# A change to a kernel

A Trainium2 kernel in raw Bass. Each change is traced through the code before it is run; then its result is given, and at the end why.

## The inputs

From the reference program:

~~~python
D_MODEL = 1024
BATCH = 1
SEQ = 1024
DEPTH = 1
GRID_W = 64
CTX_LEN = 256
D_MIX = D_MODEL
RET_DIM = 64
RET_WIDTH = D_MIX // 2
RET_HEADS = RET_WIDTH // RET_DIM
RWKV_DIM = 64
RWKV_WIDTH = D_MIX - RET_WIDTH
RWKV_HEADS = RWKV_WIDTH // RWKV_DIM
DECAY_LORA = 64
ICLR_LORA = 64
GATE_LORA = 128
CHUNK = 128
CONV_W = 3
N_EXPERTS = 16
EC_CAPACITY = 2
D_EXPERT = D_MODEL
ROPE_BASE = 10000.0
NORM_EPS = 1e-6
RWKV_GN_EPS = 64e-5
RET_COLS = 5 * RET_WIDTH
RWKV_SPLITS = (RWKV_WIDTH, RWKV_WIDTH, RWKV_WIDTH, DECAY_LORA, DECAY_LORA, ICLR_LORA, GATE_LORA, GATE_LORA)
RWKV_COLS = sum(RWKV_SPLITS)
D_IN = RET_COLS + RWKV_COLS
CHUNK_2 = 64
Q_BLOCK = 128
MAX_STREAM_OFFSET = 65536
LRU_WIDTH = D_MODEL
LRU_BLOCKS = 8
CONV_WIDTH = 4
LRU_C = 8.0
ATTN_HEADS = 8
ATTN_HEAD_DIM = D_MODEL // (2 * ATTN_HEADS)
ATTN_V_DIM = 2 * ATTN_HEAD_DIM
ATTN_QK_WIDTH = ATTN_HEADS * 2 * ATTN_HEAD_DIM
ATTN_WIDTH = ATTN_HEADS * ATTN_V_DIM
ROPE_THETA = 500000.0
MEM_TOKENS = 256
TOP_K = 2
def setup_inputs(seed=0):
    out = dict(first_inputs(seed))
    for name, value in second_inputs(seed + 1).items():
        if name != "x":
            out[name + "_2"] = value
    return out
def setup_inputs(seed=0):
    import zlib
    import numpy as np
    out = dict(_drawn_inputs(seed))
    spreads = {}
    factors = {'lru_ba_2': 24.692,
     'lru_bx_2': 8.0,
     'q_norm_2': 3.174,
     'k_norm_2': 3.111,
     'lambda_q1_2': 8.0,
     'lambda_k1_2': 8.0,
     'subln_2': 3.581,
     'norm_cx_2': 6.627,
     'norm_mem_2': 5.928,
     'cq_norm_2': 8.0,
     'ck_norm_2': 8.0,
     'b_group_2': 30.192,
     'b_router_2': 37.12,
     'lambda_q2_2': 8.0,
     'lambda_k2_2': 8.0,
     'norm_ffn_2': 8.0}
    for name, (base, spread) in spreads.items():
        noise = np.random.default_rng([zlib.crc32(name.encode()), seed]).standard_normal(out[name].shape)
        drawn = base * np.exp(spread * noise) if base else spread * noise
        out[name] = __import__('jax').numpy.asarray(drawn.astype(out[name].dtype))
    for name, factor in factors.items():
        out[name] = (out[name] * factor).astype(out[name].dtype)
    return out
~~~

## The kernel

This version passes the check below. Parts that the changes do not touch are left out, as marked.

~~~python
import math
from contextlib import ExitStack
import numpy as np
import concourse.bass as bass
from concourse import mybir
F32 = mybir.dt.float32
F32R = mybir.dt.float32r
I32 = mybir.dt.int32
U32 = mybir.dt.uint32
ALU = mybir.AluOpType
ACT = mybir.ActivationFunctionType
AX_X = mybir.AxisListType.X
ds = bass.ds
P = 128
BANK = 512
# ... lines 16 to 18 left out
TC = 256
TT = T + TC
NT, NTC = T // P, TC // P
# ... lines 22 to 24 left out
RW = 512
PAIRS = RW // P
GN_EPS = 64e-5
D_IN = 5 * RW + 3 * RW + 64 * 3 + 128 * 2
# ... lines 29 to 35 left out
GROUPS, EPG = 4, 8
# ... lines 37 to 44 left out
CONST, CW = fill(0, [("ident", 128), ("pair", 128), ("pairx", 128), ("ones", 128), ("lower", 128),
# ... lines 46 to 53 left out
class Stage:
# ... lines 55 to 59 left out
    def sb(self, name, shape, dt=F32):
        return self.ctx.enter_context(self.nc.sbuf_tensor(f"{self.name}_{name}", shape, dt))
# ... lines 62 to 81 left out
def opening(nc, bank, cst, w_mod, b_mod, cvec, gains, tables, sc, ctx, x, hT):
    COLT = 4
    PIECE = COLT * BANK
    R = 6
    N = NTC + NT
    with Stage(nc, "opening") as st:
# ... lines 88 to 95 left out
        w_in, x_in = [st.sem(f"w_in{i}") for i in range(R)], [st.sem(f"x_in{i}") for i in range(N)]
# ... lines 97 to 99 left out
        ev = [st.sem("ev_act"), st.sem("ev_dve")]
# ... lines 101 to 103 left out
        with nc.Block() as block:
# ... lines 105 to 144 left out
            def evacuate(eng, e, i):
# ... lines 146 to 150 left out
                for j in range(4):
                    k = 4 * e + j
                    dst, src, gk, sk = hT[:, k, t], b[:, j * P:(j + 1) * P], gs[:, 1, k, r:r + 1], gs[:, 0, k, r:r + 1]
# ... lines 154 to 211 left out
def norm_T(nc, bank, name, cst, x, ntok, actT, at, gcol=None, scol=None, gvec=None, svec=None,
# ... lines 213 to 216 left out
    with Stage(nc, name) as st:
# ... lines 218 to 223 left out
        g_in, ssq, ms, root, rstd, scaled, stored = (st.sem(s) for s in
                                                     ("g_in", "ssq", "ms", "root", "rstd", "scaled", "stored"))
        tr, ev = st.sem("transposed"), [st.sem("ev_act"), st.sem("ev_dve")]
# ... lines 227 to 230 left out
        with nc.Block() as block:
# ... lines 232 to 250 left out
            def evacuate(eng, e, i):
# ... lines 252 to 255 left out
                if by_rows:
                    dst, src = actT[:, 4 * e:4 * e + 4, t], b[:, :].rearrange("p (k t) -> p k t", k=4)
# ... lines 258 to 260 left out
                for j in range(4):
                    k = 4 * e + j
                    dst, src, g = actT[:, k, t], b[:, j * P:(j + 1) * P], gcol[:, k:k + 1]
# ... lines 264 to 310 left out
            def _(pe):
                for i in range(n):
                    pe.wait_ge(scaled, per * (i + 1))
                    if i >= 2:
                        pe.wait_ge(ev[0], 4 * (i - 1))
                        pe.wait_ge(ev[1], 4 * (i - 1))
                    for k in range(KD):
                        ins = nc.tensor.transpose(bank[2 * (i % 2) + k // 4][:, (k % 4) * P:(k % 4 + 1) * P],
# ... lines 319 to 324 stand in the diff
    PIECES = len(ROWS) * KD
    def __init__(self, w_mod, b_mod, gains, sc, one, mod):
        self.w_mod, self.b_mod, self.gains, self.sc, self.one, self.mod = w_mod, b_mod, gains, sc, one, mod
    def column(self, v):
# ... lines 329 to 341 stand in the diff
        hi, lo = split or (st.sb("hi", [P, KD, tok], F32R), st.sb("lo", [P, KD, tok], F32R))
        ob = st.sb("out", [P, 2, tok])
        hi_ready, lo_ready, x_hi, x_lo = (st.sem(n) for n in ("hi_ready", "lo_ready", "x_hi", "x_lo"))
        w_in = [st.sem("w_in0"), st.sem("w_in1")]
        mm = [st.sem("mm_act"), st.sem("mm_dve")]
        ev = [st.sem("ev_act"), st.sem("ev_dve")]
        stored = [st.sem("stored0"), st.sem("stored1")]
# ... lines 349 to 353 left out
        with nc.Block() as block:
            @block.sync
            def _(sp):
                def load(g):
                    n = sum(size[g])
                    sp.dma_start(raw[:, g % 2, :, 0:n], w[:, g * GW + col0:g * GW + col0 + n].rearrange("(k p) n -> p k n", p=P))\
                        .then_inc(w_in[g % 2], 16)
# ... lines 361 to 371 left out
                if later is not None:
                    sp.wait_ge(x_lo, KD)
                    for v, (dst_row, gain) in enumerate(later.ROWS):
                        c = later.column(v)
                        sp.dma_start(row(6, v), later.b_mod[0:1, c:c + D]).then_inc(row_in, 16)
                        if gain is not None:
                            sp.dma_start(row(7, v), later.gains[0:1, gain, :]).then_inc(row_in, 16)
                    sp.wait_ge(row_in, 16 * 7)
                    for p in range(later.RING):
                        load_piece(p)
                for g in range(G):
                    if g + 2 < G:
                        sp.wait_ge(hi_ready, g + 1)
# ... lines 385 to 392 stand in the diff
                        for v, (dst_row, gain) in enumerate(later.ROWS):
                            if g == later.turn(v):
                                sp.wait_ge(row_out, v + 1)
                                sp.dma_start(later.mod[dst_row:dst_row + 1, :], row(6 if gain is None else 7, v)).then_inc(row_stored, 16)
                if later is not None:
                    sp.wait_ge(row_stored, 16 * len(later.ROWS))
                for e in range(2):
                    sp.wait_ge(stored[e], 16 * G)
            @block.tensor
            def _(pe):
                def sums(v):
                    pe.wait_ge(piece_done, KD * (v + 1))
                    for j in range(2):
                        last = nc.tensor.matmul(bank[6 + j][32 * v:32 * v + 1, :], later.one,
                                                actT[:, 4 + v % 2, j * BANK:(j + 1) * BANK], start=True, stop=True)
                    last.then_inc(sum_mm, 1)
                for g in range(G):
                    for v in range(0 if later is None else len(later.ROWS)):
                        if g == later.turn(v):
                            sums(v)
# ... lines 413 to 421 stand in the diff
                                w_hi, w_lo = (wt[:, g % 2, i, k, e * P:e * P + width] for i in range(2))
                                x_h, x_l = hi[:, k, a:a + n], lo[:, k, a:a + n]
                                for i, (l, r) in enumerate(((w_hi, x_h), (w_lo, x_h), (w_hi, x_l))):
                                    ins = nc.tensor.matmul(bank[e * nch + c][0:width, 0:n], l, r,
                                                           start=(k == 0 and i == 0), stop=(k == KD - 1 and i == 2))
                            ins.then_inc(mm[e], 1)
            def drain(eng, e, g):
# ... lines 429 to 436 stand in the diff
            @block.scalar
            def _(act):
                def leading(g):
# ... lines 440 to 446 stand in the diff
                for k in range(0 if split is not None else KD):
                    nc.scalar.activation(hi[:, k, :], actT[:, k, :], ACT.Copy).then_inc(x_hi, 1)
# ... lines 449 to 451 left out
                for g in range(G):
                    drain(act, 0, g)
                    if g + 2 < G:
                        leading(g + 2)
            @block.vector
            def _(dve):
                def rest(g):
# ... lines 459 to 465 stand in the diff
                    if p >= later.PIECES:
                        return
                    v, k = p // KD, p % KD
                    dve.wait_ge(piece_in[p % later.RING], 16 * (p // later.RING + 1))
# ... lines 470 to 521 left out
def retention(nc, bank, cst, tabs, uT, lT):
    NB = TT // P
    H = 64
    with Stage(nc, "ret") as st:
# ... lines 526 to 536 left out
        S = st.sb("S", [P, 2, 2, NB, H])
# ... lines 538 to 550 left out
        half = [slice(0, H), slice(H, 2 * H)]
        tr_bank, sc_bank, y_bank = bank[0:2], bank[2:4], bank[4:6]
        st_bank, bc_bank = bank[6], [bank[7], bank[6]]
        def tok(j):
            return slice(j * P, (j + 1) * P)
        with nc.Block() as block:
            @block.sync
            def _(sp):
                def load(p):
                    b = p % 2
                    if p >= 2:
# ... lines 562 to 568 stand in the diff
                        sp.dma_start(din[:, b, :, d, :], tabs["din"][d, 2 * p:2 * p + 2].rearrange("h j i -> j h i"))\
                            .then_inc(pair_in[b], 16)
                    for t, n in ((qd, "qd"), (kd, "kd")):
                        sp.dma_start(t[:, b], tabs[n][:, p].rearrange("d p t -> p d t")).then_inc(pair_in[b], 16)
                    sp.dma_start(cd[:, b], tabs["cdec"][p]).then_inc(pair_in[b], 16)
                def load_gates(p):
                    if p >= 2:
                        sp.wait_ge(s["lat_ready"], p - 1)
                    for d in range(2):
                        sp.dma_start(g[:, p % 2, d, :], uT[p * P + (3 + d) * RW:p * P + (3 + d) * RW + P, LAT]).then_inc(g_in[p % 2], 16)
# ... lines 579 to 759 left out
            def _(dve):
# ... lines 761 to 783 left out
                def scan(p):
# ... lines 785 to 787 left out
                    for i in range(1, NB - 1):
                        for d in range(2):
                            o = ORDER[d]
                            before = kvm[:, o[0], d, :] if i == 1 else S[:, p % 2, d, o[i], :]
# ... lines 792 to 850 left out
def rwkv_prepare(nc, bank, cst, col, tabs, x, uT, prim, vT, wcol, bonus, gate):
    U0 = 5 * RW
    L0 = U0 + 3 * RW
    NBK = TT // P
    PARTS = [(0, TC), (TC, BANK), (TC + BANK, BANK)]
    NP = len(PARTS)
    UNITS = PAIRS * NP
    STEPS = UNITS + NP
    R = 4
# ... lines 860 to 864 left out
    with Stage(nc, "prep") as st:
# ... lines 866 to 883 left out
        rin_in, lora_in = [st.sem(f"rin_in{c}") for c in range(NP)], [st.sem(f"lora_in{n}") for n in range(4)]
# ... lines 885 to 889 left out
        LORAS = ((wl, P, 0), (al, HD, 128), (gl[:, 0, :], P, 192), (gl[:, 1, :], P, 320))
# ... lines 891 to 893 left out
        def blocks(n):
            p, c, a, m = unit(n)
            return slice(p * NBK + a // P, p * NBK + (a + m) // P)
        def latent(n):
            return n % NP > 0
        def lat(n):
# ... lines 900 to 909 stand in the diff
        with nc.Block() as block:
            @block.sync
            def _(sp):
                def load_unit(n):
# ... lines 914 to 920 stand in the diff
                        r0 = U0 + 2 * RW + p * P + HD * (1 - h)
                        sp.dma_start(rin[HD * h:HD * h + HD, c, 2, o:o + hi - lo], uT[r0:r0 + HD, lo:hi]).then_inc(rin_in[c], 16)
                def store_unit(n):
                    p, c, a, m = unit(n)
                    b = blocks(n)
                    sp.wait_ge(s["ring_ev"], ring_at["v", n] + 1)
                    sp.dma_start(vT[b].rearrange("b c t -> c b t"), u[:, n % R, 2, 0:m].rearrange("p (b t) -> p b t", t=P))\
                        .then_inc(v_out[n % R], 16)
                    for done, src, at in ((s["o0"], ex[:, n % 2, 2], (0, 2)), (s["o2"], xo[:, n % 2], (4, 5)),
                                          (s["o3"], ex[:, n % 2, 1], (6, 7)), (s["o1"], ex[:, n % 2, 0], (1, 3))):
                        sp.wait_ge(done, n + 1)
                        for d in range(2):
                            sp.dma_start(prim[b, at[d]].rearrange("b c t -> c b t"), src[:, d, 0:m].rearrange("p (b t) -> p b t", t=P))\
                                .then_inc(p_out[n % 2], 16)
                    if latent(n):
                        t = slice(a - TC, a - TC + m)
                        sp.wait_ge(s["ring_ev"], ring_at["b", n] + 1)
                        sp.dma_start(gate[:, p * P:(p + 1) * P, t].rearrange("d c t -> c d t"), gt[:, 0:2, 0:m]).then_inc(g_out, 16)
                        sp.wait_ge(s["bonus"], lat(n + 1))
# ... lines 940 to 942 left out
                    load_unit(n)
                for n in range(STEPS):
# ... lines 945 to 951 stand in the diff
                for k in range(2):
                    sp.wait_ge(p_out[k], 16 * 8 * (UNITS // 2))
                sp.wait_ge(b_out, 16 * lat(UNITS))
                sp.wait_ge(g_out, 16 * lat(UNITS))
            @block.gpsimd
            def _(pool):
                def diagonals(p):
                    for k, nm in enumerate(("conv_r", "conv_k", "conv_v")):
# ... lines 960 to 975 left out
                for n in range(UNITS):
# ... lines 977 to 983 left out
                    if c == 0 and p + 2 < PAIRS:
                        pool.wait_ge(s["ring_mm"], ring_at["r", NP * p + NP - 1] + 1)
                        diagonals(p + 2)
            @block.tensor
            def _(pe):
                def place(key):
                    i = ring_at[key]
                    if i >= 3:
                        pe.wait_ge(s["ring_ev"], i - 2)
# ... lines 993 to 1004 stand in the diff
                        ins.then_inc(s["ring_mm"], 1)
                def lora(n):
# ... lines 1007 to 1068 left out
            def _(act):
                for n in range(4):
# ... lines 1071 to 1074 left out
                    act.dma_start(lraw[0:rows, at + TC + 3:at + TC + 3 + T], uT[r0:r0 + rows, TC:TT]).then_inc(lora_in[n], 16)
# ... lines 1076 to 1084 left out
                def taken(key):
                    act.wait_ge(s["ring_mm"], ring_at[key] + 1)
                    return ring[ring_at[key] % 3]
                def conv_out(n, which):
                    p, c, a, m = unit(n)
                    if which == "k" and n >= R:
                        act.wait_ge(s["o1"], n - R + 1)
                        act.wait_ge(s["bonus"], lat(n - R + 1))
                        act.wait_ge(v_out[n % R], 16 * (n // R))
                    o = taken((which, n))
                    if which == "k":
                        if n:
                            act.wait_ge(s["sel_mm"], n)
                        nc.scalar.activation(sqk[:, 0:m], o[:, 0:m], ACT.Square, scale=pc(p, "k_k")).then_inc(s["squared"], 1)
                    nc.scalar.activation(u[:, n % R, STREAM[which], 0:m], o[:, 0:m], ACT.Copy).then_inc(s["ring_ev"], 1)
# ... lines 1100 to 1127 left out
                def gate_out(n):
                    m = unit(n)[3]
                    for d in range(2):
                        o = taken(("fb"[d], n))
                        if d == 0 and lat(n):
                            act.wait_ge(g_out, 16 * lat(n))
                        nc.scalar.activation(gt[:, d, 0:m], o[:, 0:m], ACT.Copy).then_inc(s["ring_ev"], 1)
# ... lines 1135 to 1137 left out
                for i in range(STEPS):
# ... lines 1139 to 1141 left out
                    if i < UNITS:
                        conv_out(i, "k")
                        conv_out(i, "v")
# ... lines 1145 to 1151 stand in the diff
                        nc.scalar.activation(gl[:, :, :], gl[:, :, :], ACT.Tanh, scale=0.5).then_inc(s["gl_tanh"], 1)
                    if 0 <= n + 1 < UNITS:
                        affine(n + 1)
                    if n >= 0 and latent(n):
                        gate_out(n)
            @block.vector
            def _(dve):
# ... lines 1159 to 1161 left out
                def lora_conv(n, done):
                    dst, rows, _ = LORAS[n]
# ... lines 1164 to 1207 left out
                def results(n):
                    p, c, a, m = unit(n)
                    e, un = ex[:, n % 2], u[:, n % R]
                    def both(one):
                        return one.unsqueeze(1).to_broadcast([P, 2, m])
                    dve.wait_ge(s["exps"], 3 * n + 1)
                    nc.vector.scalar_tensor_tensor(e[:, 2, :, 0:m], e[:, 2, :, 0:m], -2.0, both(kk[:, 0:m]), ALU.mult, ALU.mult)\
                        .then_inc(s["o0"], 1)
                    dve.wait_ge(s["exps"], 3 * n + 2)
                    dve.wait_ge(s["b"], n + 1)
                    nc.vector.tensor_tensor(xo[:, n % 2, :, 0:m], e[:, 1, :, 0:m], both(th[:, n % R, 2, 0:m]), ALU.mult).then_inc(s["o2"], 1)
# ... lines 1219 to 1225 stand in the diff
                            dve.wait_ge(b_out, 16 * lat(n))
                        nc.vector.tensor_tensor(gt[:, 2, 0:m], mid[:, 0:m], un[:, 2, 0:m], ALU.mult).then_inc(s["bonus"], 1)
# ... lines 1228 to 1242 left out
def rwkv_chunks(nc, bank, cst, tabs, prim, vT, wcol, mt, nn, re, yi):
    NBK = TT // P
    NL = len(LEVELS)
    Q = PAIRS * NBK
    R = 4
    H = CH
    with Stage(nc, "chunks") as st:
        pr = st.sb("pr", [P, R, 8, P])
        vt = st.sb("vt", [P, R, P])
# ... lines 1252 to 1257 left out
        Y0 = st.sb("Y0", [P, R, 2, 2, 2, H])
        T1 = st.sb("T1", [P, 2, 2, H])
# ... lines 1260 to 1266 stand in the diff
        idc = cst[:, CONST["idc"]:CONST["idc"] + H]
# ... lines 1268 to 1301 stand in the diff
                    if used:
                        pool.wait_ge(s["ta_mm"], q * 2 - 6)
# ... lines 1304 to 1308 left out
                with pool.Fori(0, Q // R - 1) as it:
# ... lines 1310 to 1312 left out
            def _(pe):
                def after(sem, value):
                    pe.wait_ge(s[sem], value)
# ... lines 1316 to 1362 left out
                def ta(q, j, d):
# ... lines 1364 to 1368 left out
                    ins.then_inc(s["ta_mm"], 1)
                def results(q, j, d):
                    o = d * H
                    def out_a(h, c):
                        nc.tensor.matmul(Cb[c][half[h], o:o + H], TT_[half[c], d, h, 0, :], LL[half[c], j, h, d, 0, 1, :],
                                         start=True, stop=True)
                    def out_v(h, c):
                        nc.tensor.matmul(Cb[c][half[1 - h], P + o:P + o + H], TT_[half[c], d, h, 1, :], LL[half[c], j, h, d, 0, 1, :],
                                         start=True, stop=False)
# ... lines 1378 to 1383 stand in the diff
                def states(q, j, d):
                    o = 2 * P + d * H
                    last = []
                    def to_m(h, c):
                        nc.tensor.matmul(Cb[c][half[h], o:o + H], TT_[half[c], d, h, 0, :], rows[half[c], j, d, 0, half[h]],
                                         start=True, stop=True)
                    def to_n(h, c):
                        nc.tensor.matmul(Cb[c][half[h], P + o:P + o + H], rows[half[c], j, d, 0, half[h]], TT_[half[c], d, h, 1, :],
# ... lines 1392 to 1400 left out
                def step(q, j, levels, pre, post, evac):
# ... lines 1402 to 1446 left out
                    def turn():
                        if pre:
                            if post:
                                after("ta_ev", q * 2)
                            rows_T(q + 1, jn)
                    def out0():
# ... lines 1453 to 1459 stand in the diff
                            states(q - 1, jp, 0)
                    def out1():
                        if post:
                            after("ta_ev", q * 2)
# ... lines 1464 to 1467 left out
                    def loaded():
                        if pre:
                            pe.wait_ge(s_in[jn], in_count(q + 1, jn))
# ... lines 1471 to 1486 left out
            def _(act):
                def copy(dst, src, sem):
                    nc.scalar.activation(dst, src, ACT.Copy).then_inc(s[sem], 1)
# ... lines 1490 to 1498 left out
                def lakv(q, j):
                    for h in range(2):
                        act.wait_ge(s["lakv_mm"], q * 2 + (h + 1))
                        copy(Y0[:, j, :, h, 1, :], Gb[h][:, 0:P].rearrange("p (d t) -> p d t", d=2), "lakv_ev")
                def t1(q, l):
                    for g in range(2):
                        act.wait_ge(s["t1_mm"], q * 10 + (2 * l + g + 1))
                        copy(T1[:, g].rearrange("p h t -> p (h t)"), Lb[g][:, 0:P], "t1_ev")
                def ta(q, d):
# ... lines 1508 to 1517 stand in the diff
                def step(q, j, levels, pre, post, evac):
                    jn, je = (j + 1) % R, (j - 2) % R
# ... lines 1520 to 1545 left out
            def _(dve):
# ... lines 1547 to 1560 left out
                def pp(q, j, l):
                    for g in range(2):
                        dve.wait_ge(s["p_mm"], q * 10 + (2 * l + g + 1))
                        c = slice(0, H) if l < NL - 1 else slice(H, 2 * H)
                        nc.vector.copy_predicated(X[:, j, g, :, c], msk[:, g, 1 + l, :, c],
                                                  Lb[g][:, P:3 * P].rearrange("p (h t) -> p h t", h=2)[:, :, c])\
                            .then_inc(s["x_ev"], 1)
                    if l < NL - 1:
                        for g in range(2):
                            dve.wait_ge(s["x_ev"], q * 10 + (2 * l + g + 1))
# ... lines 1571 to 1580 stand in the diff
                    jn, je = (j + 1) % R, (j - 2) % R
                    if evac:
                        out(q - 2, je)
# ... lines 1584 to 1595 left out
def rwkv_states(nc, bank, wcol, mt, nn, re, yi, y):
    NBK = TT // P
    H = CH
    with Stage(nc, "states") as st:
        S = st.sb("S", [P, 2, 2, PAIRS, H])
# ... lines 1601 to 1603 left out
        p_mm, s_ready, y_mm, y_ev, y_ready = (st.sem(x) for x in ("p_mm", "s_ready", "y_mm", "y_ev", "y_ready"))
# ... lines 1605 to 1608 left out
        half = [slice(0, H), slice(H, 2 * H)]
# ... lines 1610 to 1680 left out
def rwkv_combine(nc, bank, cst, tabs, y, bonus, gate, lT):
    with Stage(nc, "comb") as st:
# ... lines 1683 to 1694 left out
        def tok(j):
# ... lines 1696 to 1806 left out
def rwkv(nc, bank, cst, col, tabs, x, uT, scratch, lT, upto=9):
    NBK = TT // P
    Q = PAIRS * NBK
    prim, vT = scratch("prim", Q, 8, P, P), scratch("vT", Q, P, P)
    bonus, gate = scratch("bonus", RW, T), scratch("gate", 2, RW, T)
    re, yi = scratch("re", 2, P, Q, P), scratch("yi", 2, P, Q, P)
    hold = ExitStack()
    with hold:
# ... lines 1815 to 1819 left out
        with nc.sbuf_tensor("y", [P, 2, PAIRS, T], F32) as y:
            rwkv_states(nc, bank, wcol, mt, nn, re, yi, y)
            rwkv_combine(nc, bank, cst, tabs, y, bonus, gate, lT)
def gemm_rows(nc, bank, name, cst, actT, K, w, x, out, hT, grow=None, exchanged=(), h_col=None, h_rows=None, h_out=None, parts=None):
    KK = K // P
    per = 1 if h_rows is None else len(h_rows)
    with Stage(nc, name) as st:
# ... lines 1827 to 1834 left out
        w_in, g_in, x_in = [st.sem(f"w_in{r}") for r in range(4)], st.sem("g_in"), [st.sem(f"x_in{i}") for i in range(4)]
        mm, ssq, ms, root, rstd, scaled, out_ready = (st.sem(n) for n in
                                                      ("mm", "ssq", "ms", "root", "rstd", "scaled", "out_ready"))
        stored = [st.sem(f"stored{i}") for i in range(4)]
# ... lines 1839 to 1843 left out
        ev, h_stored = ([st.sem(f"{n}{i}") for i in range(2)] for n in ("ev", "h_stored"))
# ... lines 1845 to 1849 left out
                def load(k):
                    if k >= 4:
                        sp.wait_ge(w_lo, k - 3)
                    if k in exchanged:
                        for h in range(2):
                            sp.dma_start(room[64 * h:64 * h + 64, k % 4, :],
                                         w[k * P + 64 * (1 - h):k * P + 64 * (1 - h) + 64, :]).then_inc(w_in[k % 4], 16)
                    else:
                        sp.dma_start(room[:, k % 4, :], w[k * P:(k + 1) * P, :]).then_inc(w_in[k % 4], 16)
# ... lines 1859 to 2041 left out
        g_in, h_in, ssq, ms, root, rstd, scaled, added, hsq, hms, hroot, hrstd, normed, tr, hi_ready, lo_ready, stored = (
            st.sem(n) for n in ("g_in", "h_in", "ssq", "ms", "root", "rstd", "scaled", "added", "hsq", "hms", "hroot", "hrstd",
                                "normed", "tr", "hi_ready", "lo_ready", "stored"))
# ... lines 2045 to 2133 left out
        self.first = room[:, :, :].rearrange("p (r k) n -> p r k n", k=2)
# ... lines 2135 to 2137 left out
        n, half = n % self.RAW, self.RAW // 2
# ... lines 2139 to 2151 left out
        w_in, l_mm, l_ev, tr, chain, e_ready, af_mm, af_ev, ixf_ready, fin_mm, fin = (
            st.sem(n) for n in ("w_in", "l_mm", "l_ev", "tr", "chain", "e_ready", "af_mm", "af_ev", "ixf_ready", "fin_mm", "fin"))
# ... lines 2154 to 2221 left out
    RAW, R = ahead.RAW, 4
# ... lines 2223 to 2247 left out
                def load(n, src):
                    if n < RAW:
                        return
                    sp.wait_ge(s["lo_ready"], n - RAW + 1)
                    sp.dma_start(raw(n), src).then_inc(raw_in[n % RAW], 16)
# ... lines 2253 to 2460 left out
        w_in = [st.sem(f"w_in{i}") for i in range(RAW)]
        stored = [st.sem(f"stored{i}") for i in range(2)]
# ... lines 2463 to 2839 left out
        half = [slice(0, H2), slice(H2, 2 * H2)]
# ... lines 2841 to 2862 left out
                def load(h):
                    rows = slice(h * P, (h + 1) * P)
                    sp.dma_start(q[:, h % 2, :], qkT[0, rows, :]).then_inc(qkv_in[h % 2], 16)
                    sp.dma_start(k[:, h % 2, :], qkT[1, rows, :]).then_inc(qkv_in[h % 2], 16)
                    sp.dma_start(v[:, h % 2, :, :], v_rows[:, rows].rearrange("(n p) d -> p n d", p=P)).then_inc(qkv_in[h % 2], 16)
# ... lines 2868 to 3108 left out
    RAW, R = 2, 3
# ... lines 3110 to 3117 left out
        w_in, g_in = [st.sem(f"w_in{i}") for i in range(RAW)], [st.sem(f"g_in{i}") for i in range(2)]
# ... lines 3119 to 3121 left out
                def load(n):
                    if n >= GROUPS_OF:
                        return
                    if n >= RAW:
                        sp.wait_ge(s["w_lo_ready"], n - RAW + 1)
                    c = n // 2
                    sp.dma_start(raw[:, n % RAW], (w_a, w_b)[n % 2][:, c * P:(c + 1) * P].rearrange("(k p) n -> p k n", p=P))\
                        .then_inc(w_in[n % RAW], 16)
# ... lines 3130 to 3238 left out
        w_in = [[st.sem(f"w_in{k}{n}") for n in range(3)] for k in range(2)]
# ... lines 3240 to 3245 left out
                def load(it, k, n):
                    src = w_q if n == 0 else w_kv
                    sp.dma_start(w[:, k, n], src[:, ds(it * (2 * P) + (k * P + (MH * P if n == 2 else 0)), P)]
                                 .rearrange("(k p) n -> p k n", p=P)).then_inc(w_in[k][n], 16)
# ... lines 3250 to 3390 left out
    G, W = GROUPS, GROUPS + E2
# ... lines 3392 to 3405 left out
        G_ = st.sb("G", [P, NT, E2])
        cn = st.sb("cn", [P, 6, E2])
        ov = st.sb("ov", [P, E2, 8])
        ob = st.sb("ob", [P, NOVER, E2])
# ... lines 3410 to 3550 left out
        loaded, tr, done = st.sem("loaded"), st.sem("tr"), st.sem("done")
# ... lines 3552 to 3564 left out
def experts2(nc, bank, name, cst, h, w_gate_up, w_down, ye, idx, first, blocks, gathered, before, eid=None):
# ... lines 3566 to 3575 left out
        w_in = [[st.sem(f"w_in{k}{i}") for i in range(3)] for k in range(LB)]
        stored = [st.sem(f"stored{k}") for k in range(LB)]
        ident = cst[:, CONST["ident"]:CONST["ident"] + P]
        TURNS = blocks // LB
        def load(sp, e, k, i):
            if i < 2:
                src = w_gate_up[ds(e, 1), :, i * BANK:(i + 1) * BANK].rearrange("o (k p) n -> p (o k) n", p=P)
                dst = w[:, k, i].rearrange("p (k n) -> p k n", k=8)
            else:
                src = w_down[ds(e, 1), :, :].rearrange("o (k p) n -> p (o k) n", p=P)
                dst = w[:, k, 2].rearrange("p (k n) -> p k n", k=4)
            sp.dma_start(dst, src).then_inc(w_in[k][i], 16)
# ... lines 3588 to 3595 left out
            def store(it, k):
                sp.wait_ge(s["y_ready"], it * (2 * LB) + (2 * k + 3))
                sp.sem_inc(s["turns"], 1)
                sp.dma_start(ye[ds(it * (LB * P) + (first + k) * P, P), :], y[:, k, :]).then_inc(stored[k], 16)
# ... lines 3600 to 3606 left out
                        sp.sem_inc(s["turns"], 1)
# ... lines 3608 to 3627 left out
                    pool.sem_inc(s["turns"], 1)
                    nc.gpsimd.tensor_copy(cur[:, k:k + 1], idx[:, ds(it * LB + (first + LB + k), 1)]).then_inc(s["cur_ready"], 1)
                    pool.wait_ge(s["cur_ready"], it * LB + (LB + k + 1))
                    pool.sem_inc(s["turns"], 1)
# ... lines 3632 to 3721 left out
def experts2_own(nc, bank, cst, h, w_gate_up, w_down, ye, idx, gathered):
    RAW, R = 10, 4
    with Stage(nc, "moe2") as st:
# ... lines 3725 to 3747 left out
        with nc.Block() as block:
            @block.sync
            def _(sp):
                def load(n, src):
                    if n >= RAW:
                        sp.wait_ge(s["lo_ready"], n - RAW + 1)
                    sp.dma_start(raw[:, n % RAW], src).then_inc(raw_in[n % RAW], 16)
                def store(e):
                    sp.wait_ge(s["y_ready"], 2 * e + 2)
                    sp.dma_start(ye[e * P:(e + 1) * P, :], y[:, :]).then_inc(s["stored"], 16)
# ... lines 3758 to 3911 left out
def combine2(nc, x, ye, dest, weight, out, gathered, out_stored):
    R = 4
    with Stage(nc, "comb2") as st:
        xt, g = st.sb("x", [P, R, D]), st.sb("g", [P, R, 2, D])
        x_in = [st.sem(f"x_in{i}") for i in range(R)]
        got, first, done = st.sem("got"), st.sem("first"), st.sem("done")
# ... lines 3918 to 3951 left out
def program(nc, x, tabs, out, stop=None):
# ... lines 3953 to 3955 left out
    bank = [psum[:, i * BANK:(i + 1) * BANK] for i in range(8)]
# ... lines 3957 to 3959 left out
    uT = scratch("uT", D_IN, TT)
    hold = ExitStack()
    with hold:
        hT = hold.enter_context(nc.sbuf_tensor("hT", [P, KD, TT], F32))
# ... lines 3964 to 3970 stand in the diff
    x1, h2, acc, x2 = scratch("x1", T, D), scratch("h2", T, D), scratch("acc", T, D), scratch("x2", T, D)
    tokens_in, rows_added = nc.alloc_semaphore("tokens_in"), nc.alloc_semaphore("rows_added")
    experts = ExitStack()
    with experts:
        idx = experts.enter_context(nc.sbuf_tensor("idx", [P, E1 + 1], U32))
        gates = experts.enter_context(nc.sbuf_tensor("gates", [P, E1], F32))
        with nc.sbuf_tensor("lT", [P, KD, T], F32) as lT:
# ... lines 3978 to 3983 left out
            with nc.sbuf_tensor("h2T", [P, KD, T], F32) as h2T:
# ... lines 3985 to 3993 left out
def second(nc, psum, bank, cst, col, tabs, x, scratch, x1, acc, gate_row, x2, out, stop=None):
# ... lines 3995 to 4004 left out
    with nc.sbuf_tensor("dest", [P, 2 * NT], U32) as dest, nc.sbuf_tensor("weight", [P, 2 * NT], F32) as weight,\
            nc.sbuf_tensor("eid", [P, NOVER + 1], I32) as eid, nc.sbuf_tensor("slot", [P, NB + 1], U32) as idx:
        with nc.sbuf_tensor("h_hi", [P, KD, T], F32R) as h_hi, nc.sbuf_tensor("h_lo", [P, KD, T], F32R) as h_lo:
# ... lines 4008 to 4010 left out
            with nc.sbuf_tensor("g_w", [P, 2, 2, KD, P], F32R) as g_w, nc.sbuf_tensor("g_raw", [P, 2, KD, P], F32) as g_raw,\
                    nc.sbuf_tensor("g_out", [P, 4, BANK], F32) as g_out:
                pass
            with nc.sbuf_tensor("mT", [P, KD, T], F32) as mT:
                with nc.sbuf_tensor("attn_raw", [P, KD, T], F32) as attn:
                    pass
                with nc.sbuf_tensor("attn_rest", [P, KD, T], F32R) as attn_rest:
                    diff_attention(nc, psum, bank, cst, col, x, qkT, v_rows, attn, (h_hi, h_lo), g_w, g_raw, g_out, uT2[5 * D:7 * D, :])
                    with nc.sbuf_tensor("lru_raw", [P, KD, T], F32) as lru:
                        pass
                    with nc.sbuf_tensor("lru_rest", [P, KD, T], F32R) as lru_rest:
# ... lines 4022 to 4028 left out
                with nc.sbuf_tensor("cT", [P, MH, T], F32) as cT:
                    with nc.sbuf_tensor("memT", [P, KD, MEM], F32) as memT:
# ... lines 4031 to 4038 left out
                tok = cst[:, CONST["tok"]:CONST["tok"] + NT]
# ... lines 4040 to 4107 left out
def columns(x):
# ... lines 4109 to 4144 left out
    both = np.stack([np.asarray(x["c"], np.float32).reshape(D), np.asarray(x["c_ctx"], np.float32).reshape(D)])
# ... lines 4146 to 4168 left out
~~~

## The check

Each version is built for the chip and then run in the instruction-level simulator with its race detector on. The run must end, and the outputs must be finite and agree with the reference within bounds. A version can fail by a data race, a semaphore race, a deadlock, NaN or inf, wrong values, a read of memory that it has not written, or a refusal by the build. The simulator fills memory that was never written with NaN and refuses most reads of bytes that still belong to an earlier tile. The race detector takes semaphore waits and drains, with what follows from them, as order. Queue order serves between TensorE's matmuls and transposes, except in the row-tile case below; on another engine it does not order a compute instruction's write after an earlier compute instruction's read, whatever the distance. It also counts as data races, when nothing orders them, two engines on one PSUM bank and 32-partition quadrant, reads included; two matmuls from different row tiles of one tiling mode into one bank and quadrant; and two Pool instructions in which different Q7 cores both read or both write the same 16 partitions, the cores being counted from each operand's start partition. A wait on an engine's compute instruction covers its earlier compute instructions. Most reads of SBUF or PSUM bytes last written under another tensor's name are refused, padding included.

## Change 1, to the kernel above

~~~diff
--- before.py
+++ after.py
@@ -319,6 +319,7 @@
                                                   xt[:, i, k * P:(k + 1) * P], ident)
                         if k % 4 == 3:
                             ins.then_inc(tr, 1)
+NO_CONTEXT = (0, 1, 6, 7, 8, 9, 10, 11, 17)
 class Later:
     ROWS = ((MOD_GT1, 1), (MOD_S2, None), (MOD_G2, 2), (MOD_GT2, 3))
     PER, RING = 3, 4
@@ -329,13 +330,15 @@
         return 2 * D + v * D
     def turn(self, v):
         return (KD * v + KD - 1) // self.PER + 2
-def gemm_T(nc, bank, name, actT, tok, w, col0, widths, dst, later=None, split=None):
+def gemm_T(nc, bank, name, actT, tok, w, col0, widths, dst, later=None, split=None, late=()):
     full, last = widths
-    chunks = [(a, min(BANK, tok - a)) for a in range(0, tok, BANK)]
-    nch = len(chunks)
+    nch = (tok + BANK - 1) // BANK
     GW = 2 * P
     size = [(P, P)] * full + list(last)
     G = len(size)
+    begin = [TC if g in late else 0 for g in range(G)]
+    chunks = [[(a, min(BANK, tok - a)) for a in range(begin[g], tok, BANK)] for g in range(G)]
+    before = [sum(len(chunks[j]) for j in range(g)) for g in range(G + 1)]
     with Stage(nc, name) as st:
         raw = st.sb("raw", [P, 2, KD, GW])
         wt = st.sb("w", [P, 2, 2, KD, GW], F32R)
@@ -385,8 +388,9 @@
                         sp.wait_ge(lo_ready, g + 1)
                         load(g + 2)
                     for e in range(2):
-                        sp.wait_ge(ev[e], nch * (g + 1))
-                        sp.dma_start(dst[g * GW + e * P:g * GW + e * P + size[g][e], :], ob[0:size[g][e], e, :]).then_inc(stored[e], 16)
+                        sp.wait_ge(ev[e], before[g + 1])
+                        sp.dma_start(dst[g * GW + e * P:g * GW + e * P + size[g][e], begin[g]:tok], ob[0:size[g][e], e, begin[g]:tok])\
+                            .then_inc(stored[e], 16)
                     if later is not None:
                         for p in range(later.PER * g, later.PER * (g + 1)):
                             load_piece(p + later.RING)
@@ -413,9 +417,9 @@
                     pe.wait_ge(lo_ready, g + 1)
                     for e in range(2):
                         if g:
-                            pe.wait_ge(ev[e], nch * g)
+                            pe.wait_ge(ev[e], before[g])
                         width = size[g][e]
-                        for c, (a, n) in enumerate(chunks):
+                        for c, (a, n) in enumerate(chunks[g]):
                             for k in range(KD):
                                 if g == 0 and e == 0 and c == 0 and split is None:
                                     pe.wait_ge(x_lo, k + 1)
@@ -429,8 +433,8 @@
                 if g:
                     eng.wait_ge(stored[e], 16 * g)
                 width = size[g][e]
-                for c, (a, n) in enumerate(chunks):
-                    eng.wait_ge(mm[e], g * nch + c + 1)
+                for c, (a, n) in enumerate(chunks[g]):
+                    eng.wait_ge(mm[e], before[g] + c + 1)
                     o, i = ob[0:width, e, a:a + n], bank[e * nch + c][0:width, 0:n]
                     ins = nc.scalar.activation(o, i, ACT.Copy) if e == 0 else nc.vector.tensor_copy(o, i)
                     ins.then_inc(ev[e], 1)
@@ -440,7 +444,7 @@
                     n = sum(size[g])
                     act.wait_ge(w_in[g % 2], 16 * (g // 2 + 1))
                     if g >= 2:
-                        act.wait_ge(mm[1], nch * (g - 1))
+                        act.wait_ge(mm[1], before[g - 1])
                     nc.scalar.activation(wt[:, g % 2, 0, :, 0:n], raw[:, g % 2, :, 0:n], ACT.Copy).then_inc(hi_ready, 1)
                 if split is not None:
                     leading(0)
@@ -459,7 +463,7 @@
                     n = sum(size[g])
                     dve.wait_ge(hi_ready, g + 1)
                     if g >= 2:
-                        dve.wait_ge(mm[1], nch * (g - 1))
+                        dve.wait_ge(mm[1], before[g - 1])
                     nc.vector.tensor_tensor(wt[:, g % 2, 1, :, 0:n], raw[:, g % 2, :, 0:n], wt[:, g % 2, 0, :, 0:n], ALU.subtract)\
                         .then_inc(lo_ready, 1)
                 def piece(p):
@@ -562,7 +566,8 @@
                         sp.wait_ge(s["sc_ready"], 8 * (p - 1))
                         sp.wait_ge(s["q_scaled"], 2 * (p - 1))
                     for t, a, loaded in ((q, 0, q_in), (k, RW, k_in), (v, 2 * RW, v_in)):
-                        sp.dma_start(t[:, b, :], uT[p * P + a:p * P + a + P, :]).then_inc(loaded[b], 16)
+                        first = TC if t is q else 0
+                        sp.dma_start(t[:, b, first:], uT[p * P + a:p * P + a + P, first:]).then_inc(loaded[b], 16)
                         if p == 0 and t is k:
                             sp.dma_start(ax[:, :, :], tabs["ax"].rearrange("a p t -> p a t")).then_inc(s["ax_in"], 16)
                     for d in range(2):
@@ -900,10 +905,12 @@
             return sum(1 for t in range(n) if latent(t))
         def pc(p, name, i=0):
             return pcs[:, p, PCOL[name] + i:PCOL[name] + i + 1]
+        def streams(n):
+            return "kvr" if latent(n) else "kv"
         ring_at = {}
         for n in range(STEPS):
-            for k in range(3 if n < UNITS else 0):
-                ring_at["kvr"[k], n] = len(ring_at)
+            for which in streams(n) if n < UNITS else "":
+                ring_at[which, n] = len(ring_at)
             for d in range(2 if n >= NP and latent(n - NP) else 0):
                 ring_at["fb"[d], n - NP] = len(ring_at)
         STREAM = {"r": 0, "k": 1, "v": 2}
@@ -914,7 +921,7 @@
                     p, c, a, m = unit(n)
                     lo, hi = (a - 1 if c == 2 else a), a + m + (1 if c == 1 else 0)
                     o = 0 if c == 2 else 1
-                    for k in range(2):
+                    for k in range(0 if latent(n) else 1, 2):
                         r0 = U0 + k * RW + p * P
                         sp.dma_start(rin[:, c, k, o:o + hi - lo], uT[r0:r0 + P, lo:hi]).then_inc(rin_in[c], 16)
                     for h in range(2):
@@ -945,7 +952,7 @@
                     if n >= NP:
                         store_unit(n - NP)
                     if n < UNITS - NP:
-                        sp.wait_ge(s["ring_mm"], ring_at["r", n] + 1)
+                        sp.wait_ge(s["ring_mm"], ring_at[streams(n)[-1], n] + 1)
                         load_unit(n + NP)
                 for k in range(R):
                     sp.wait_ge(v_out[k], 16 * (UNITS // R))
@@ -993,12 +1000,12 @@
                     return ring[i % 3]
                 def conv(n):
                     p, c, a, m = unit(n)
-                    pe.wait_ge(rin_in[c], 64 * (p + 1))
+                    pe.wait_ge(rin_in[c], (64 if latent(n) else 48) * (p + 1))
                     if n == 0:
                         pe.wait_ge(s["padded"], 20)
                     if c == 0:
                         pe.wait_ge(s["diag"], 9 * (p + 1))
-                    for which in "kvr":
+                    for which in streams(n):
                         o, k = place((which, n)), STREAM[which]
                         for t in range(3):
                             ins = nc.tensor.matmul(o[:, 0:m], dg[:, p % 2, 3 * k + t, :], rin[:, c, k, t:t + m], start=(t == 0), stop=(t == 2))
@@ -1145,7 +1152,8 @@
                     if n >= 0:
                         exponentials(n)
                     if i < UNITS:
-                        conv_out(i, "r")
+                        if latent(i):
+                            conv_out(i, "r")
                         tanhs(i)
                     if i == 0:
                         act.wait_ge(s["gl_conv"], 2)
@@ -1219,7 +1227,11 @@
                     nc.vector.tensor_tensor(e[:, 1, :, 0:m], e[:, 1, :, 0:m], both(un[:, 1, 0:m]), ALU.mult).then_inc(s["o3"], 1)
                     dve.wait_ge(s["exps"], 3 * n + 3)
                     dve.wait_ge(s["wc"], 2 * n + 2)
-                    nc.vector.tensor_tensor(e[:, 0, :, 0:m], e[:, 0, :, 0:m], both(un[:, 0, 0:m]), ALU.mult).then_inc(s["o1"], 1)
+                    if latent(n):
+                        dve.wait_ge(s["ring_ev"], ring_at["r", n] + 1)
+                        nc.vector.tensor_tensor(e[:, 0, :, 0:m], e[:, 0, :, 0:m], both(un[:, 0, 0:m]), ALU.mult).then_inc(s["o1"], 1)
+                    else:
+                        dve.sem_inc(s["o1"], 1)
                     if latent(n):
                         dve.wait_ge(s["bon_mm"], lat(n + 1))
                         if lat(n):
@@ -1260,7 +1272,7 @@
         TT_ = st.sb("TT", [P, 2, 2, 2, H])
         res, yis = st.sb("res", [P, 2, 2, H]), st.sb("yis", [P, 2, 2, H])
         names = ("tab_in", "tr", "rows_ev", "g_mm", "ll", "x_id", "x_one", "x_tr", "lakv_mm", "lakv_ev", "t1_mm", "t1_ev",
-                 "p_mm", "x_ev", "x_turned", "ta_mm", "ta_ev", "y_mm", "c_dve", "c_act", "stored", "turns")
+                 "p_mm", "x_ev", "x_turned", "ta_mm", "ta_ev", "y_mm", "c_dve", "c_act", "stored")
         s = {n: st.sem(n) for n in names}
         s_in = [st.sem(f"in{j}") for j in range(R)]
         ident = cst[:, CONST["ident"]:CONST["ident"] + P]
@@ -1268,34 +1280,36 @@
         Lb, Gb, Tb, Cb = bank[0:2], bank[2:4], bank[4:6], bank[6:8]
         half = [slice(0, H), slice(H, 2 * H)]
         PER_IN = 16 * 2
+        def latent(q):
+            return q % NBK >= NTC
+        c_dve = [sum(4 if latent(t) else 2 for t in range(q)) for q in range(Q + 1)]
+        c_act = [sum(6 if latent(t) else 4 for t in range(q)) for q in range(Q + 1)]
+        stored = [sum(32 if latent(t) else 0 for t in range(q)) for q in range(Q + 1)]
         def each_step(step):
             for q in range(Q + 2):
                 step(q, q % R, levels=q < Q, pre=q < Q - 1, post=1 <= q <= Q, evac=q >= 2)
         with nc.Block() as block:
             @block.sync
             def _(sp):
-                sp.sem_inc(s["stored"], 1)
                 sp.dma_start(msk[:, :, :, :, :], tabs["msk"]).then_inc(s["tab_in"], 16)
                 sp.dma_start(stk[:, :], tabs["stk"]).then_inc(s["tab_in"], 16)
-                def load(q, j):
-                    sp.dma_start(pr[:, j], prim[ds(q, 1)].rearrange("o n c t -> c (o n) t")).then_inc(s_in[j], 16)
-                    sp.dma_start(vt[:, j, :], vT[ds(q, 1)].rearrange("o c t -> c (o t)")).then_inc(s_in[j], 16)
+                def load(q):
+                    j = q % R
+                    sp.dma_start(pr[:, j], prim[q].rearrange("n c t -> c n t")).then_inc(s_in[j], 16)
+                    sp.dma_start(vt[:, j, :], vT[q]).then_inc(s_in[j], 16)
                 def store(q):
-                    sp.wait_ge(s["c_dve"], q * 4 + 4)
-                    sp.wait_ge(s["c_act"], q * 6 + 6)
-                    sp.sem_inc(s["turns"], 1)
-                    for dst, src in ((re, res), (yi, yis)):
-                        sp.dma_start(dst[:, :, ds(q, 1), :].rearrange("d c o t -> c d (o t)"),
+                    sp.wait_ge(s["c_dve"], c_dve[q + 1])
+                    sp.wait_ge(s["c_act"], c_act[q + 1])
+                    for dst, src in ((re, res), (yi, yis)) if latent(q) else ():
+                        sp.dma_start(dst[:, :, q, :].rearrange("d c t -> c d t"),
                                      src[:, :, :, :].rearrange("p d c t -> p d (c t)")).then_inc(s["stored"], 16)
-                for j in range(R):
-                    load(j, j)
-                with sp.Fori(0, Q // R - 1) as it:
-                    for j in range(R):
-                        store(it * R + j)
-                        load(it * R + (R + j), j)
-                for j in range(R):
-                    store(Q - R + j)
-                sp.wait_ge(s["stored"], 32 * Q + 1)
+                for q in range(R):
+                    load(q)
+                for q in range(Q):
+                    store(q)
+                    if q + R < Q:
+                        load(q + R)
+                sp.wait_ge(s["stored"], stored[Q])
             @block.gpsimd
             def _(pool):
                 def identity(q, j, used):
@@ -1378,6 +1392,8 @@
                     def out_v2(h, c):
                         nc.tensor.matmul(Cb[c][half[1 - h], P + o:P + o + H], vrow[half[c], j, half[1 - h]],
                                          LL[half[c], j, h, d, 1, 1, :], start=False, stop=True)
+                    if not latent(q):
+                        return
                     four(out_a)
                     four(out_v)
                     four(out_v2)
@@ -1453,7 +1469,7 @@
                         if post:
                             after("ta_ev", q * 2 - 1)
                             if evac:
-                                after("c_act", q * 6 - 6)
+                                after("c_act", c_act[q - 1])
                             results(q - 1, jp, 0)
                     def state0():
                         if post:
@@ -1508,10 +1524,11 @@
                     act.wait_ge(s["ta_mm"], q * 2 + (d + 1))
                     copy(TT_[:, d].rearrange("p h a t -> p (h a t)"), Tb[d][:, 0:2 * P], "ta_ev")
                 def out(q, j, c):
-                    act.wait_ge(s["c_dve"], q * 4 + (2 * c + 2))
-                    if c == 0:
-                        act.wait_ge(s["stored"], q * 32 + 1)
-                    copy(yis[:, :, c, :], Cb[c][:, P:2 * P].rearrange("p (d t) -> p d t", d=2), "c_act")
+                    act.wait_ge(s["c_dve"], c_dve[q] + (c + 1) * (2 if latent(q) else 1))
+                    if latent(q):
+                        if c == 0 and stored[q]:
+                            act.wait_ge(s["stored"], stored[q])
+                        copy(yis[:, :, c, :], Cb[c][:, P:2 * P].rearrange("p (d t) -> p d t", d=2), "c_act")
                     for d in range(2):
                         nc.scalar.activation(nn[:, d, 2 * (q % NBK) + c, q // NBK, :], Cb[c][:, 3 * P + d * H:3 * P + (d + 1) * H], ACT.Copy,
                                              scale=wcol[:, d, 2 * q + c:2 * q + c + 1]).then_inc(s["c_act"], 1)
@@ -1571,10 +1588,12 @@
                             nc.vector.transpose(X[:, j, g, :, H:2 * H], X[:, j, g, :, 0:H]).then_inc(s["x_turned"], 1)
                 def out(q, j):
                     dve.wait_ge(s["y_mm"], q + 1)
-                    dve.wait_ge(s["stored"], q * 32 + 1)
+                    if latent(q) and stored[q]:
+                        dve.wait_ge(s["stored"], stored[q])
                     for c in range(2):
                         b = Cb[c][:, :].rearrange("p (w d t) -> p w d t", w=4, d=2)
-                        nc.vector.tensor_tensor(res[:, :, c, :], b[:, 0], pr[:, j, 1:4:2, half[c]], ALU.add).then_inc(s["c_dve"], 1)
+                        if latent(q):
+                            nc.vector.tensor_tensor(res[:, :, c, :], b[:, 0], pr[:, j, 1:4:2, half[c]], ALU.add).then_inc(s["c_dve"], 1)
                         nc.vector.tensor_tensor(mt[:, :, 2 * (q % NBK) + c, q // NBK, :], b[:, 2], idc.unsqueeze(1).to_broadcast([P, 2, H]), ALU.add)\
                             .then_inc(s["c_dve"], 1)
                 def step(q, j, levels, pre, post, evac):
@@ -3964,7 +3983,7 @@
         sc = hold.enter_context(nc.sbuf_tensor("sc", [P, KD, 2], F32))
         opening(nc, bank, cst, x["w_mod"], x["b_mod"], tabs["cvec"], x["norm_gains"],
                 [(cst[:, :], tabs["cst"]), (col[:, :], tabs["cols"])], sc, x["ctx"][0], x["x"][0], hT)
-        gemm_T(nc, bank, "proj1", hT, TT, x["w_in"][0], 0, (D_IN // 512 * 2, ((P, P), (P, 64))), uT,
+        gemm_T(nc, bank, "proj1", hT, TT, x["w_in"][0], 0, (D_IN // 512 * 2, ((P, P), (P, 64))), uT, late=NO_CONTEXT,
                later=Later(x["w_mod"], x["b_mod"], x["norm_gains"], sc, cst[:, CONST["ones"]:CONST["ones"] + 1], mod))
     if stop == "proj1":
         return
~~~

### Trace

1. Inventory.
- `NO_CONTEXT`, `late`, `begin`, `chunks`, `before`: chunk lists per group in `gemm_T`, touching banks `e*nch+c`, `ob`, `dst`, `mm`, `ev`, `stored`.
- Retention: q loaded from column TC on.
- `rwkv_prepare`: no r stream for context units. Touches `ring_at`, `rin`, `rin_in`, `ring_mm`, `ring_ev`, `o1`.
- `results`: for a context unit the o1 multiply becomes `dve.sem_inc(s["o1"], 1)`. For a latent unit a `ring_ev` wait is added.
- `rwkv_chunks`: "turns" dropped, SP loops unrolled, counts become prefix sums, context outputs (`res`, `yis`, `re`, `yi`, part of `Cb`) skipped.
- `program`: `late=NO_CONTEXT` for proj1.

2. Which columns are late? GW=256, D_IN=4544, G=16+2=18.
- Groups 0,1 are columns 0-511, retention q.
- Groups 6-9 are 1536-2559, the two gates.
- Groups 10,11 are 2560-3071, r at U0.
- Group 17 is 4352-4543. With L0=4096, `gl` starts at L0+192=4288, so group 17 is wholly gate lora.
- k and v of both mixers, `wl` and `al` (4096-4287) stay full.

3. `gemm_T`, first trips.
- TT=1280 and nch=3. Late: (256,512),(768,512), two chunks. Full: three chunks.
- before = 0,2,4,7,10,13,16,18,...
- Banks e*3+c stay in 0..5, clear of banks 6 and 7 used by `sums`.
- g=0: PE increments mm[e] twice, and the drain waits for 1, 2. SP waits ev[e] >= before[1]=2 and stores columns 256:1280, exactly what was drained.
- g=2: PE waits ev >= before[2]=4, and the drain waits for 5,6,7.
- g=17: two chunks, ending at before[18], which SP waits for.

4. Can `wt` be overwritten early? Group g needs group g-2 finished on e=1. `before[g - 1]` counts groups 0..g-2. For g=2 that is 2, all of group 0. Group 0's first chunk still waits x_lo for every k. Other callers have late=(), which makes begin 0 and before[g]=nch*g. The drain waits `stored[e], 16 * g`, still one DMA per e and group. Closed.

5. Retention. Gates are read as `uT[..., LAT]`, which suits groups 6-9. q takes `first = TC`, and both slices are 1024 wide. q_in still gets 16 per load. Does an instruction read q[:, b, 0:TC]? The rotation and scaling stand in lines 579 to 759 and 761 to 783, left out. The wait `sc_ready, 8 * (p - 1)` counts eight increments per pair, from four score steps of two latent blocks each, one increment per head. That points to latent queries, though it does not prove the span of the scaling.

6. r loads. Latent c=1: lo=256, hi=769. c=2: lo=767, hi=1280. Neither reaches below 256, so no r column of uT left unwritten is fetched. A context unit issues k plus two v halves, 3*16=48. A latent one issues 64. `rin_in` is indexed by c, so c=0 only ever counts 48s: 48*(p+1) is right. The buffer reuse wait takes `streams(n)[-1]`: "v" for context, "r" for latent, the last conv of the unit in each case.

7. Ring order. Entries: unit 0 k,v = 0,1. Unit 1 k,v,r = 2,3,4. Unit 2 = 5,6,7. Unit 3 k,v = 8,9, with no f/b since unit 0 is context. Unit 4 = 10,11,12, then f,b of unit 1 = 13,14. ACT drains k, v, then r only if latent, then `gate_out`, in the same order. `place` needs ring_ev >= i-2, which holds with this FIFO drain. Pool's `ring_at["r", NP*p+NP-1]` is a c=2 unit, so that key exists. Any "r" key on a context unit in the left-out lines cannot be seen.

8. The new latent wait `ring_ev >= ring_at["r", n] + 1`: ACT evacuates r at step n, while its lagged index (fixed by the f/b order) is three steps later. The value is reached before these exponentials, so no cycle. Context `un[:, 0]` is no longer read by the printed multiply, and the bonus part is inside `if latent(n)`.

9. Does `dve.sem_inc(s["o1"], 1)` protect what the multiply protected?
- For context unit 0 it follows the o3 multiply, which reads `un[:, 1]`. ACT overwrites that slot at `conv_out(4, "k")` after o1 >= 1.
- DVE waits exps >= 3 and wc >= 2 between them. Neither shows the o3 multiply complete.
- v_out does not help, because its DMA is issued before SP's o3 wait. SP's load for unit 4 follows only earlier stores.
- The Trainium skill warns that an increment on a sequencer-only instruction can fire before earlier engine work finishes. On silicon this edge is weaker.
- The check states that a wait on an engine's compute instruction covers its earlier compute instructions. Read that way, o1 still covers o3. Whether a bare increment counts so is the open risk.

10. Data behind that o1: SP stores `ex[:, n%2, 0]` to prim 1 and 3. DVE waited exps >= 3n+3 before the increment, so ACT's write is ordered through it. prim 1 and 3 are therefore written for context, without the factor r, and the later full `pr` load reads no unwritten DRAM. Count of o1 stays one per unit, so n+1 and n-R+1 keep their meaning.

11. Chunks, counts. Q=40, NBK=10, context q%10 in {0,1}.
- DVE `out`: context two mt increments, latent four. c_dve = 0,2,4,8,...
- ACT: context four nn increments, latent six. c_act = 0,4,8,14,...
- ACT for q=0 waits 1 then 2; for q=2 it waits 4+2=6, then 8. Each follows every DVE read of that Cb[c], so ACT and DVE do not share the bank.
- PE before `results(q-1)` waits c_act[q-1], the sum through q-2. At q=2 that is 4, all of unit 0. At q=40, index 39 is in range.

12. `stored`. stored[2]=0, so q=2 skips the wait, with no prior store reading `res` or `yis`. q=3 waits 32, the two DMAs of q=2. q=12 waits 256, the eight stores of the first pair. Final: 32 units * 32 = 1024. The initial +1 is gone from every printed user.

13. Does a context `store` let load(q+4) in too soon? It still waits c_dve[q+1] and c_act[q+1]. DVE's mt follows y_mm >= q+1, and mt is formed from the state matmuls of q. So the slot's PE readers are finished. s_in gets 32 per load, 10 loads per slot. Shapes: prim[q] becomes [P,8,P], and re[:, :, q, :] becomes [P,2,P] against `p d (c t)` = [P,2,128].

14. Skipped `results`: the return omits only three `four` calls, with no increment among them. DVE's b[:, 0] and ACT's P:2P are not read for context. b[:, 2] and 3P+ come from `states`, whose printed matmuls begin with start=True. mt and nn are still complete.

15. Left-out users: the `re`/`yi` reads in `rwkv_states`. `y` is [P, 2, PAIRS, T], latent only, which agrees with skipping context. The printed lora load takes TC:TT. No printed line contradicts the change.

16. Weighing. All printed counts agree at first, middle and last trips, and every skipped region is unread in printed code. The riskiest new access is ACT's rewrite of `u[:, n%R, 1]` after context o3, closed by conv_out's o1 wait if DVE's increment carries its earlier work. Next come unseen reads of q's context columns. The forecast is a pass, with a data race as the main alternative.

Verdict before the run: it passes the check (chance of passing: 70 in 100).

### Result

The version failed with a data race.

~~~text
RaceCondition: Single-core race (core 0)
WRITE(prep_u) without proper synchronization with prior op READ(prep_u) which is DVE instruction #472, but this WRITE is only synchronized with DVE instructions through #469.
Prior Instruction I-6520 : DVE TensorTensor out=[dt.float32@prep_ex_set+1024:[[6144, 128], [512, 2], [1, 256]]] in=[dt.float32@prep_ex_set+1024:[[6144, 128], [512, 2], [1, 256]], dt.float32@prep_u_set+512:[[6144, 128], [0, 2], [1, 256]]] op=AluOpType.mult  update:S[prep_o3]++1
Current Instruction I-6197 : ACT Activation out=[dt.float32@prep_u_set+512:[[6144, 128], [1, 512]]] in=[dt.float32@psum_set+512:[[4096, 128], [1, 512]], 0, 1, 0] func=ActivationFunctionType.Copy  update:S[prep_ring_ev]++1
~~~

## Trying a fix

Step 9 found it: DVE #472 is the o3 multiply reading `u`; ACT's `ring_ev` copy overwrites that slot, synchronized only through #469. The bare `o1` increment does not carry #472. DVE must see `o3` first; waiting there keeps `o1`'s meaning for every waiter.

~~~diff
--- before.py
+++ after.py
@@ -1232,4 +1232,5 @@
                         nc.vector.tensor_tensor(e[:, 0, :, 0:m], e[:, 0, :, 0:m], both(un[:, 0, 0:m]), ALU.mult).then_inc(s["o1"], 1)
                     else:
+                        dve.wait_ge(s["o3"], n + 1)
                         dve.sem_inc(s["o1"], 1)
                     if latent(n):
~~~

`o3` rises once per unit, so n + 1 means this unit's multiply has completed, and with it the earlier `o1` increments. ACT's wait on `o1` then follows the read. No count changes, and DVE waits only for its own issued work, so no cycle arises. The remaining risks are a bare increment not passing on that wait's order and a later fault in the chunks or in left-out lines. Chance of passing: 76 in 100.

The patched version passed the check.

The pass confirms that waiting for `o3` before the bare increment supplies the missing order; the patched version was not run on a chip. It cures the fault and keeps the change: the r stream and the o1 multiply are still skipped for context units. "DVE must see `o3` first" is too strong: by the printed lines, an ACT wait on `o3` in `conv_out` would order this overwrite too.

## Why change 1 failed

The rule, from the Trainium skill's page "PSUM — Partial Sum Buffer": a sequencer increment by itself is no completion signal for engine work issued before it. Before the change the o1 multiply carried the increment; as an engine instruction behind the o3 multiply, it covered that read too. A chip lacks the order too. Whether the timing would ever expose it is not run.

The trace in hindsight. Step 9 reached the place and the overwriting unit, then left the finding open: "Read that way, o1 still covers o3." That reading treats `dve.sem_inc` as a compute instruction, while the check speaks of "A wait on an engine's compute instruction". The printed `else:` branch has no `.then_inc` on any DVE operation, so the missing edge could be seen before the run. Its "SP's load for unit 4 follows only earlier stores" is also inexact: by the printed loop `load_unit(4)` comes at `n` = 1 and the first store, `store_unit(0)`, at `n` = 3, so that load follows no store. It still gives no order for the read.

Step 10's "keep their meaning" is false of the failing version: the count still reached n+1, but for a context unit it no longer signalled completed DVE work. The patched version restores that meaning. Step 16 then ranked a missing edge as a mere risk and forecast a pass.

To carry over. When a skipped instruction's semaphore count is kept up by a bare `sem_inc`, list every access that waiters on it protect, reads by earlier instructions of that engine included. Each needs a completion signal: an increment on an engine instruction that completes at or after it, a wait on such an increment before the bare one, or a drain. An access that another wait already orders needs none.
